# A change to a kernel

A Trainium2 kernel in raw Bass. Each change is traced through the code before it is run; then its result is given, and at the end why.

## The inputs

From the reference program:

~~~python
D_MODEL = 1024
BATCH = 1
SEQ = 512
DEPTH = 2
N_MIXERS = 2
HEAD_DIM = 64
A_Q_HEADS = 12
A_KV_HEADS = 4
A_GROUP = A_Q_HEADS // A_KV_HEADS
WINDOW = 128
BLOCK = 128
SPAN = BLOCK + 2 * WINDOW
B_HEADS = 12
GRID_W = 64
NB_ROWS_MAX = 8
NB_COLS = 16
MEM_HEADS = 4
MEM_LEN = 256
N_BUCKETS = 32
MAX_DISTANCE = 128
D_FF = -(-8 * D_MODEL // (3 * 256)) * 256
RMS_EPS = 1e-6
A_IN = (A_Q_HEADS + 2 * A_KV_HEADS + MEM_HEADS) * HEAD_DIM
B_IN = (3 * B_HEADS + MEM_HEADS) * HEAD_DIM
MIX_WIDTH = (A_Q_HEADS + MEM_HEADS) * HEAD_DIM
NEG = -1e30
DEPTH_2 = 1
CHUNK = 64
RWKV_HEAD_DIM = 64
RWKV_WIDTH = D_MODEL
RWKV_HEADS = RWKV_WIDTH // RWKV_HEAD_DIM
CONV_WIDTH = D_MODEL
CONV_KERNEL = 31
DECAY_LORA = D_MODEL // 16
A_LORA = D_MODEL // 16
V_LORA = D_MODEL // 32
G_LORA = D_MODEL // 8
D_FF_2 = -(-8 * D_MODEL // (3 * 256)) * 256
N_IN_COLS = 3 * RWKV_WIDTH + 2 * CONV_WIDTH + 2 * D_MODEL
LN_EPS = 1e-5
GN_EPS = 64e-5
_drawn_inputs = setup_inputs
def setup_inputs(seed=0):
    out = dict(first_inputs(seed))
    for name, value in second_inputs(seed + 1).items():
        if name != "x":
            out[name + "_2"] = value
    return out
def setup_inputs(seed=0):
    import zlib
    import numpy as np
    out = dict(_drawn_inputs(seed))
    spreads = {}
    factors = {'sink_a': 8.0,
     'post_ffn_norm_2': 3.04,
     'decay_w1_2': 3.373,
     'decay_w2_2': 3.676,
     'gn_w_2': 4.063,
     'gn_b_2': 48.262,
     'conv_b_2': 8.0,
     'conv_ln_b_2': 36.916,
     'conv_ln_w_2': 5.798}
    for name, (base, spread) in spreads.items():
        noise = np.random.default_rng([zlib.crc32(name.encode()), seed]).standard_normal(out[name].shape)
        drawn = base * np.exp(spread * noise) if base else spread * noise
        out[name] = __import__('jax').numpy.asarray(drawn.astype(out[name].dtype))
    for name, factor in factors.items():
        out[name] = (out[name] * factor).astype(out[name].dtype)
    return out
~~~

## The kernel

This version passes the check below. Parts that the changes do not touch are left out, as marked.

~~~python
import numpy as np
import concourse.bass as bass
from concourse import mybir
from contextlib import ExitStack
P = 128
D = 1024
KD = D // P
TOK = 512
NT = TOK // P
HD = 64
HEADS = 12
MEM = 256
# ... lines 13 to 16 left out
C = 64
# ... lines 18 to 78 left out
M_STRICT, M_INCL, M_UP, M_LOW, M_EYE = 0, 1, 2, 3, 9
class Panel:
    def __init__(self, src, kc, scale=None, split=False):
        self.src, self.kc, self.scale, self.split = src, kc, scale, split
# ... lines 83 to 86 left out
def build(nc, t, out, scratch):
# ... lines 88 to 91 left out
    with ctx:
# ... lines 93 to 96 left out
        sg = Signals()
        base = 16512
        cursor = [base]
        def at(name, shape, offset, dt=f32):
            return nc.alloc_sbuf_tensor_at(name, shape, dt, offset=offset)
# ... lines 102 to 107 left out
        head_ones = take("head_ones", [P, P])
# ... lines 109 to 115 left out
        head_stat = take("head_stat", [P, 2, 2, 16])
# ... lines 117 to 128 left out
        lora_g = at("lora_g", [P, TOK], o + 6144)
# ... lines 130 to 138 left out
        h_hi = take("h_hi", [P, KD, TOK], f32r)
        h_lo = take("h_lo", [P, KD, TOK], f32r)
        h_sq = at("h_sq", [P, KD, TOK], h_off + 16384)
        h_out = at("h_out", [P, KD, TOK], h_off)
        big = cursor[0]
        unit = 16384
# ... lines 145 to 151 left out
        q_wide = at("q_wide", [P, 2, KD, TOK], h_off)
# ... lines 153 to 170 left out
        mem_in = at("mem_in", [P, 2, D], big + unit)
        vec_rows = at("vec_rows", [P, 4, P], big + unit + 8192)
        memT = at("memT", [P, KD, MEM], big + 2 * unit)
        mem_sq = at("mem_sq", [P, KD, MEM], big + 2 * unit + 8192)
        mem_t = at("mem_t", [P, KD, MEM], big + 3 * unit)
        u_r, u_k, u_v, u_w, u_kk, u_b = (at(f"u_{n}", [P, KD, TOK], big + i * unit)
# ... lines 177 to 182 stand in the diff
                            ("tri", [P, RH, C], h_off + 12288), ("z", [P, RH, C], h_off + 16384),
                            ("lak", [P, RH, C], h_off + 20480), ("xx", [P, 2, RH, C], h_off + 24576),
                            ("mrbk", [P, 2, 2, RH, C], x_off), ("bk", [P, 2, RH, C], x_off + 16384),
                            ("uv", [P, 2, 2, RH, C], big + 3 * unit)):
            wk[n] = at("wk_" + n, shape, o)
        state = at("state", [P, KD, HD], x_off + 24576)
# ... lines 189 to 191 left out
        g2 = at("g2", [P, D], o_mem)
        gate_t = [u_b[:, i, :] for i in range(2)]
        z_t = [z_stage[:, i, :] for i in range(2)]
# ... lines 195 to 197 left out
        ps = ctx.enter_context(nc.psum_tensor("ps", [P, 8, 512], f32))
        def vec(name, c, i=0):
            v = (V0[name] + i) * KD + c
            return vecs[:, v:v + 1]
# ... lines 202 to 249 left out
        for scaled in (0, 1):
            l.panels.append(Panel((t["decay_w1_2"][0].rearrange("(k p) n -> p k n", p=P),
                                   t["a_1_2"][0].rearrange("(k p) n -> p k n", p=P)), KD,
                                  scale=("wa" if scaled else None), split=True))
# ... lines 254 to 266 left out
        L = {}
# ... lines 268 to 276 left out
        last_reader = {}
# ... lines 278 to 280 left out
        used, hi_done, lo_done = sg["panel_used"], sg["w_hi_ready"], sg["w_lo_ready"]
        loaded = [sg[f"raw_loaded{i}"] for i in range(4)]
        bank_free = [sg[f"bank_free{i}"] for i in range(4)]
        hh, hl = sg["h_hi_ready"], sg["h_lo_ready"]
# ... lines 285 to 293 left out
                            u["from"] = (e, qmT[:, tile - 6, :])
# ... lines 295 to 315 left out
                            u["from"] = (e, qT[:, tile, :])
# ... lines 317 to 330 left out
        U = {0: units(0), 1: units(1)}
# ... lines 332 to 337 left out
        loaded_at, count = [], [0] * 4
        for p, pan in enumerate(panels):
# ... lines 340 to 346 stand in the diff
        LEVELS = 5
        def inverse(j):
# ... lines 349 to 374 left out
        def side(block):
            return slice(64 * block, 64 * block + 64)
# ... lines 377 to 391 left out
        def half_out(eng, kind, i, half):
            m = product_at[(kind, i)]
            eng.wait_ge(bank_out[2 * (m % 4) + half], m // 4 + 1)
# ... lines 395 to 399 left out
        while i < len(VECS):
# ... lines 401 to 407 left out
            r0, done = i * KD, 0
# ... lines 409 to 418 left out
        out_s = at("out_s", [P, NT, D], big)
        conv_steps = [(c, s) for c0 in range(0, KD, 2) for s in range(TAPS) for c in (c0, c0 + 1)]
# ... lines 421 to 426 stand in the diff
        EXP_SLOTS = {19: (0, 1), 20: (2, 3), 21: (4, 5), 22: (6, 7)}
        def decay_bank(c):
            return 4 + 2 * (c % 2)
        def scale_by_decay(dve, c):
# ... lines 431 to 437 left out
            nc.vector.scalar_tensor_tensor(u_b[:, c, :], u_b[:, c, :], -1.0, inv, ALU.mult, ALU.mult).then_inc(sg["b_tilde"], 1)
            nc.vector.tensor_tensor(u_k[:, c, :], u_k[:, c, :], inv, ALU.mult).then_inc(sg["k_tilde"], 1)
        @block.sync
        def _(sp):
# ... lines 442 to 444 left out
            for p, pan in enumerate(panels):
# ... lines 446 to 452 left out
                if b == 0:
                    sp.wait_ge(sg["tvec_out"], 16)
                    sp.wait_ge(hl, 16)
# ... lines 456 to 483 left out
                dst = raw[:, p % 4, 0:pan.kc, :]
# ... lines 485 to 496 left out
        def _(pool):
            nxt = [0]
            def split_lo(upto):
                while nxt[0] < min(upto, len(panels)):
                    p = nxt[0]
                    pan = panels[p]
                    src, hi, lo = raw[:, p % 4, 0:pan.kc, :], w_hi[p % 2][:, 0:pan.kc, :], w_lo[p % 2][:, 0:pan.kc, :]
                    k0 = 0
                    if p in in_halves:
                        k0 = 4
                        pool.wait_ge(sg["w_hi_half"], in_halves[p])
                        pool.wait_ge(sg["pair_half"], in_halves[p])
                        nc.gpsimd.tensor_tensor(lo[:, 0:4, :], src[:, 0:4, :], hi[:, 0:4, :].bitcast(f32), ALU.subtract
                                                ).then_inc(sg["w_lo_half"], 1)
                    pool.wait_ge(hi_done, p + 1)
                    if p >= 2:
                        pool.wait_ge(used, p - 1)
                    nc.gpsimd.tensor_tensor(lo[:, k0:, :], src[:, k0:, :], hi[:, k0:, :].bitcast(f32), ALU.subtract
                                            ).then_inc(lo_done, 1)
                    nxt[0] += 1
# ... lines 517 to 529 left out
            def attention(layer):
                b0 = NU * layer
                ul = U[layer]
                def put_sink(i):
                    if i < NU and ul[i]["sink"] is not None:
# ... lines 535 to 537 left out
                        nc.gpsimd.tensor_copy(score[:, i % 4, w:w + 1], ul[i]["sink"]).then_inc(sg["sink_put"], 1)
                def widen(tile):
                    for e in range(2):
                        b, src = ul[8 * tile + 4 * e]["from"]
                        ins = nc.gpsimd.tensor_scalar(q_wide[:, e, tile, :], src, head_ones[:, 64 * b:64 * b + 1], None, ALU.mult)
                    ins.then_inc(sg["q_wide_ready"], 1)
                pool.wait_ge(used, last_reader[2 if layer == 0 else 5])
# ... lines 545 to 552 stand in the diff
                if name == "down1":
                    split_lo(L[name].p1)
                    scale_raw(0, 3)
                    split_lo(L[name].p1 + 1)
                    scale_raw(3, KD)
                split_lo(L[name].p1 + 2)
                added[0] += 1
                for c in range(1, KD):
                    added[0] += 1
                    pool.wait_ge(sg["post_scaled"], added[0])
                    nc.gpsimd.tensor_tensor(x_res[:, c, :], x_res[:, c, :], src[:, c, :], ALU.add
                                            ).then_inc(sg["x_new"], 1)
# ... lines 565 to 571 left out
            add_residual("out1", mix_out)
            split_lo(L["gu1"].p1)
            add_residual("down1", h_out)
            split_lo(lora.p1)
            pool.wait_ge(sg["x_new"], 8 * 5)
# ... lines 577 to 582 stand in the diff
                split_lo(L[n].p1)
            split_lo(L["z"].p0 + 1)
            def b_of(c):
                pool.wait_ge(sg["rk_ready"], c + 1)
# ... lines 587 to 599 stand in the diff
            pool.wait_ge(sg["k_tilde"], KD)
            pool.dma_start(g2[:, :], t["g_2_2"][0]).then_inc(sg["g2_loaded"], 16)
            for j in range(NC // 2):
                for e in range(2):
                    half_out(pool, "labT", j, e)
# ... lines 605 to 614 left out
            for par in range(2):
                pool.wait_ge(sg[f"z_out{par}"], 16 * 3 * KD // 2)
            for c in range(KD):
                pool.dma_start(u_kk[:, c, :], scratch["z"][c]).then_inc(sg["merge_in"], 16)
                pool.dma_start(u_w[:, c, :], scratch["z"][KD + c]).then_inc(sg["merge_in"], 16)
                pool.dma_start(u_b[:, c, :], scratch["conv"][c]).then_inc(sg["merge_in"], 16)
            pool.dma_start(x_res[:, :, :], scratch["x"]).then_inc(sg["x_in_again"], 16)
            for c in range(KD):
                split_lo(L["rwkv_out"].p0 + c + 2)
                pool.wait_ge(sg["z_sig"], 2 * (c + 1))
                nc.gpsimd.tensor_tensor(u_b[:, c, :], u_b[:, c, :], u_w[:, c, :], ALU.mult).then_inc(sg["conv_gated"], 1)
# ... lines 626 to 632 stand in the diff
        def _(act):
            nxt = [0]
            n = {"std": 0, "sq": 0, "ffn": 0}
# ... lines 636 to 640 left out
            def split_hi(upto):
                while nxt[0] < min(upto, len(panels)):
                    p = nxt[0]
                    pan = panels[p]
                    if pan.scale == "g":
                        act.wait_ge(sg["raw_scaled_g"], 1)
                    act.wait_ge(loaded[p % 4], loaded_at[p])
                    if p >= 2:
                        act.wait_ge(used, p - 1)
                    k0 = 0
                    if p in in_halves:
                        k0 = 4
                        assert halves[0] == in_halves[p]
                    nc.scalar.activation(w_hi[p % 2][:, k0:pan.kc, :], raw[:, p % 4, k0:pan.kc, :],
                                         ACT.Copy).then_inc(hi_done, 1)
                    nxt[0] += 1
            halves = [0]
            def split_hi_half(name):
                p = L[name].p0 + 2
                halves[0] += 1
                assert halves[0] == in_halves[p]
                if panels[p].scale == "wa":
                    act.wait_ge(sg["raw_scaled"], 1)
                act.wait_ge(loaded[p % 4], loaded_at[p])
                act.wait_ge(sg["pair_half"], halves[0])
                nc.scalar.activation(w_hi[p % 2][:, 0:4, :], raw[:, p % 4, 0:4, :], ACT.Copy).then_inc(sg["w_hi_half"], 1)
            def groups(name):
                l = L[name]
                for i in range(l.groups):
                    last = l.p0 + (i + 1) * l.per_group
                    split_hi(last + 1)
                    act.wait_ge(used, last)
                    if not (name in BEFORE_NORM and i == l.groups - 1):
                        split_hi(last + 2)
                    yield i, (l.g0 + i) % 4
            def copy_out(name, dst, scale=1.0):
                for i, b in groups(name):
                    nc.scalar.activation(dst(i), ps[:, b, 0:dst(i).free_size()], ACT.Copy,
                                         scale=scale).then_inc(bank_free[b], 1)
# ... lines 680 to 697 left out
            def high(version, src, gain=None, width=TOK):
                for c in range(KD):
                    act.wait_ge(sg["t_ready"], n["t"] + c + 1)
                    nc.scalar.activation(h_hi[:, c, 0:width], src[:, c, 0:width], ACT.Copy,
                                         scale=(gain(c) if gain else 1.0)).then_inc(hh, 1)
                n["t"] += KD
            n["t"] = 0
            def prenorm_late(version, x_count, gain, name, permuted=False):
                act.wait_ge(used, last_reader[version - 1])
                for c in range(KD):
# ... lines 708 to 712 left out
                    nc.scalar.activation(hi, x, ACT.Copy, scale=gain(c)).then_inc(hh, 1)
# ... lines 714 to 718 left out
            def evac_squares(name, dst, sq, permuted=False):
                for i, b in groups(name):
                    src, d, q = ps[:, b, :], dst[:, i, :], sq[:, i, :]
                    if permuted:
                        src = src.rearrange("p (c r) -> p r c", r=GRID_R)
                        d, q = (v.rearrange("p (r c) -> p r c", c=GRID_C) for v in (d, q))
                    nc.scalar.activation(q, src, ACT.Square).then_inc(sg["post_sq"], 1)
                    nc.scalar.activation(d, src, ACT.Copy).then_inc(bank_free[b], 1)
                    if i == 5:
                        nc.scalar.activation(eps[:, 7:8], eps[:, 0:1], ACT.Sqrt)
                split_hi(L[name].p1 + 2)
            def ffn(tag):
                for i, b in groups("gu" + tag):
                    f = i // 2
                    if i % 2 == 0:
                        n["ffn"] += 1
                        freed(act, L["gu" + tag].g0 + i)
                        nc.scalar.activation(silu[:, f % 2, :], silu[:, f % 2, :], ACT.Silu).then_inc(sg["silu_ready"], 1)
                        if i == 0:
                            split_hi(L["gu" + tag].p0 + 6)
                    else:
                        act.wait_ge(sg["hid_ready"], n["ffn"])
                        nc.scalar.activation(hid_hi[:, f, :], hid[:, f % 2, :], ACT.Copy).then_inc(sg["hid_hi_ready"], 1)
                evac_squares("down" + tag, h_out, h_sq)
                std()
# ... lines 744 to 749 stand in the diff
                    if i >= 3:
                        act.wait_ge(sg["pv_done"], b0 + i - 2)
# ... lines 752 to 755 left out
                    else:
                        for j, m in enumerate(rows):
                            last = nc.scalar.activation(pT[0:m, i % 3, j * P:(j + 1) * P],
                                                        ps[0:m, 3 + i % 3, j * P:(j + 1) * P], ACT.Copy)
                    last.then_inc(sg["pt_ready"], 1)
                    if i % 8 == 5 and i > 8:
                        output(i // 8 - 1)
                def output(tile):
# ... lines 764 to 769 stand in the diff
                    if i % 8 == 0 and i >= 16:
                        act.wait_ge(sg["o_norm"], 8 * layer + u["tile"] - 1)
# ... lines 772 to 786 left out
            def values(name, width=TOK):
                def turned(c):
# ... lines 789 to 794 left out
                    else:
                        dst = vtok[:, 0:NT, c0:c0 + P] if name == "v0" else mv[:, int(name[2]), :, c0:c0 + P]
                        last = nc.scalar.activation(dst, ps[:, bank, 0:width], ACT.Copy)
                    last.then_inc(sg["v_placed"], 1)
                for c, b in groups(name):
                    if name in ("mv0", "mv1"):
                        nc.scalar.activation(v_chunk[c % 2][:, 0:width], ps[:, b, 0:width], ACT.Copy).then_inc(bank_free[b], 1)
# ... lines 802 to 807 left out
            for dst, src in vec_loads:
                act.dma_start(dst, src).then_inc(sg["vec_loaded"], 16)
# ... lines 810 to 825 left out
            for c in range(KD):
                nc.scalar.activation(h_hi[:, c, 0:MEM], mem_t[:, c, :], ACT.Copy,
                                     scale=vec("norm_mem", c, 1)).then_inc(hh, 1)
# ... lines 829 to 879 left out
            for i, b in groups("conv_in"):
# ... lines 881 to 885 left out
            for i, b in groups("rkv"):
                which, c = RKV_ORDER[i // KD], i % KD
                nc.scalar.activation((u_r, u_k, u_v)[which][:, c, :], ps[:, b, :], ACT.Copy,
                                     scale=omu[:, which, c:c + 1]).then_inc(sg["rkv_own_part"], 1)
# ... lines 890 to 929 left out
            def beside(i):
                if i == 2:
                    mean()
                if i == 5:
                    for c in range(KD):
                        act.wait_ge(sg["conv_centered"], c + 1)
                        nc.scalar.activation(u_w[:, c, :], u_kk[:, c, :], ACT.Square).then_inc(sg["conv_sq"], 1)
# ... lines 937 to 949 left out
                if i == max(W_SLOTS):
                    act.wait_ge(sg["rk_sums"], KD)
                    nc.scalar.activation(rk_stat, ps[:, 7, 0:8 * KD], ACT.Copy).then_inc(sg["rk_kept"], 1)
# ... lines 953 to 958 left out
            act.wait_ge(used, last_reader[8])
# ... lines 960 to 964 left out
            for par in range(2):
                act.wait_ge(sg[f"z_out{par}"], 16 * 3 * KD // 2)
            for m, (kind, i) in enumerate(products):
                for half in range(2):
                    bank = 2 * (m % 4) + half
                    if kind == "ys" and half == 0:
                        act.wait_ge(sg["product_done"], 2 * m + 1)
                        nc.scalar.activation(u_r[:, :, i * C:(i + 1) * C], ps[:, bank, :].rearrange("p (c n) -> p c n", n=C),
                                             ACT.Copy).then_inc(bank_out[bank], 1)
                    if kind in ("v", "bk", "triT", "lv", "u") or (kind == "tri" and half == 1):
                        act.wait_ge(sg["product_done"], 2 * m + half + 1)
# ... lines 976 to 982 stand in the diff
                if c >= 2 and c < KD + 2:
# ... lines 984 to 1003 stand in the diff
            for i in range(NT):
                act.wait_ge(sg["out_t"], i + 1)
                nc.scalar.activation(out_s[:, i, 0:512], ps[:, i, :], ACT.Copy).then_inc(sg["out_ready0"], 1)
        @block.vector
        def _(dve):
# ... lines 1009 to 1030 left out
            def low(version, src, gain=None, width=TOK):
                for c in range(KD):
                    dve.wait_ge(hh, KD * version + c + 1)
                    a, hi, lo = src[:, c, 0:width], h_hi[:, c, 0:width].bitcast(f32), h_lo[:, c, 0:width]
                    if gain:
                        nc.vector.scalar_tensor_tensor(lo, a, gain(c), hi, ALU.mult, ALU.subtract).then_inc(hl, 1)
                    else:
                        nc.vector.tensor_tensor(lo, a, hi, ALU.subtract).then_inc(hl, 1)
            def x_low_of_chunk(gain, c):
                dve.wait_ge(sg["x_hi_ready"], c + 1)
                nc.vector.scalar_tensor_tensor(x_lo[:, c, :], x_res[:, c, :], gain(c), x_hi[:, c, :].bitcast(f32),
                                               ALU.mult, ALU.subtract).then_inc(sg["x_lo_ready"], 1)
            def low_of_chunk(version, src, gain, c, permuted=False):
                if version == "x":
                    return x_low_of_chunk(gain, c)
                dve.wait_ge(hh, KD * version + c + 1)
# ... lines 1047 to 1110 left out
            def ffn(post, version, gain, tag):
                prenorm_late(post, version, gain)
                l = L["gu" + tag]
                def low_of(f):
                    dve.wait_ge(sg["hid_hi_ready"], n["hid"] + f + 1)
                    nc.vector.tensor_tensor(hid_lo[:, f, :], hid[:, f % 2, :], hid_hi[:, f, :].bitcast(f32),
                                            ALU.subtract).then_inc(sg["hid_lo_ready"], 1)
                for f in range(KF):
                    g = l.g0 + 2 * f
                    dve.wait_ge(used, l.p0 + 2 * f + 1)
                    nc.vector.tensor_tensor(silu[:, f % 2, :], ps[:, g % 4, :], spread_s[:, :], ALU.mult
                                            ).then_inc(bank_free[g % 4], 1)
                    n["gate"] += 1
                    if f >= 1:
                        low_of(f - 1)
                    dve.wait_ge(used, l.p0 + 2 * f + 2)
                    nc.vector.tensor_tensor(hid[:, f % 2, :], ps[:, (g + 1) % 4, :], spread_s[:, :], ALU.mult
                                            ).then_inc(bank_free[(g + 1) % 4], 1)
                    freed(dve, g + 1)
                    dve.wait_ge(sg["silu_ready"], n["gate"])
                    nc.vector.tensor_tensor(hid[:, f % 2, :], hid[:, f % 2, :], silu[:, f % 2, :], ALU.mult
                                            ).then_inc(sg["hid_ready"], 1)
                low_of(KF - 1)
                n["hid"] += KF
            def attention(layer):
                b0 = NU * layer
                v0 = 3 if layer == 0 else 6
                ul = U[layer]
                def normalise(tile):
# ... lines 1140 to 1142 left out
                    nc.vector.tensor_tensor(tok_out[:, k, :, :], ps[:, 6 + k, :].rearrange("p (u d) -> p u d", d=HD),
                                            row_sum[:, k, :].unsqueeze(2).broadcast_to([P, 8, HD]), ALU.mult
                                            ).then_inc(sg["o_norm"], 1)
                def output(tile):
# ... lines 1147 to 1152 stand in the diff
                    dve.wait_ge(sg["s_done"], b0 + i + 1)
                    if i >= 4:
# ... lines 1155 to 1186 left out
            for c in range(KD):
                nc.vector.tensor_tensor(mem_t[:, c, :], memT[:, c, :], ps[:, 5, 0:MEM], ALU.mult
                                        ).then_inc(sg["t_ready"], 1)
# ... lines 1190 to 1252 left out
                    nc.vector.tensor_tensor(h_sq[:, c, :], x_res[:, c, :], ps[:, 5, :], ALU.mult).then_inc(sg["t_ready"], 1)
# ... lines 1254 to 1260 left out
            def conv(count):
# ... lines 1262 to 1360 left out
            for par in range(2):
                dve.wait_ge(sg[f"z_out{par}"], 16 * 3 * KD // 2)
            nc.vector.memset(state[:, :, :], 0.0).then_inc(sg["state_clear"], 1)
# ... lines 1364 to 1367 left out
            dve.wait_ge(sg["state_clear"], 1)
            for m, (kind, i) in enumerate(products):
                for half in range(2):
# ... lines 1371 to 1373 left out
                    if kind in ("labT", "lakT", "mr", "tri_first", "z"):
                        dve.wait_ge(sg["product_done"], 2 * m + half + 1)
                        mk, dst = {"labT": (M_STRICT, wk["lab_eye"][:, half::2, :]), "lakT": (M_STRICT, wk["lak"][:, half::2, :]),
                                   "tri_first": (M_LOW, wk["tri"][:, hs, :])}.get(kind, (None, None))
                        if kind == "mr":
                            mk, dst = M_INCL, wk["mrbk"][:, i[0] % 2, i[1], half::2, :]
                        if kind == "z":
                            mk, dst = M_LOW + i[1], wk["z"][:, hs, :]
                        nc.vector.tensor_tensor(dst, heads(bank, whole), mask(mk, whole), ALU.mult).then_inc(bank_out[bank], 1)
# ... lines 1383 to 1394 left out
                    elif kind == "bonus":
                        dve.wait_ge(sg["product_done"], 2 * m + half + 1)
                        v = u_v[:, 2 * i + half, :]
                        nc.vector.tensor_tensor(v, v, ps[:, bank, :], ALU.mult).then_inc(bank_out[bank], 1)
                    elif kind == "ys" and half == 1:
                        dve.wait_ge(sg["product_done"], 2 * m + 2)
# ... lines 1401 to 1406 stand in the diff
                    dve.wait_ge(sg["y_sums"], c + 1)
                    nc.vector.scalar_tensor_tensor(u_r[:, c, :], ps[:, 4 + c % 2, :], -1.0 / HD, u_r[:, c, :], ALU.mult,
                                                   ALU.add).then_inc(sg["y_centered"], 1)
                if 2 <= c < KD + 2:
                    k = c - 2
                    dve.wait_ge(sg["y_std"], k + 1)
                    if k >= 2:
                        dve.wait_ge(sg["y_spread"], k - 1)
                    nc.vector.reciprocal(head_stat[:, k % 2, 1, 0:8], head_stat[:, k % 2, 0, 0:8]).then_inc(sg["y_rec"], 1)
                if c >= 4:
# ... lines 1417 to 1430 stand in the diff
                dve.wait_ge(sg["z_sig"], 2 * c + 1)
                nc.vector.tensor_tensor(u_kk[:, c, :], ps[:, g % 4, :], u_kk[:, c, :], ALU.mult
                                        ).then_inc(bank_free[g % 4], 1)
# ... lines 1434 to 1441 stand in the diff
                nc.vector.tensor_copy(out_s[:, i - NT, 512:1024], ps[:, i, :]).then_inc(sg["out_ready1"], 1)
        @block.tensor
        def _(pe):
# ... lines 1445 to 1479 left out
            def operand(name, l, k, i, q):
# ... lines 1481 to 1485 left out
                if l.version is not None:
# ... lines 1487 to 1492 stand in the diff
                    pe.wait_ge(sg["hid_hi_ready"], n["hid"] + f + 1)
                    pe.wait_ge(sg["hid_lo_ready"], n["hid"] + f + 1)
                return hid_hi[:, f, :], hid_lo[:, f, :]
            def three(g, p, k, a, width, first, end):
# ... lines 1497 to 1501 left out
            def first_two(name):
# ... lines 1503 to 1505 left out
                pe.wait_ge(hi_done, l.p0 + 2)
                pe.wait_ge(lo_done, l.p0 + 2)
                for k in range(KD):
                    for i in range(2):
                        last = three(l.g0 + i, l.p0 + i, k, operand(name, l, k, i, 0), TOK, k == 0, k == KD - 1)
                        if k == KD - 1:
# ... lines 1512 to 1521 stand in the diff
                        freed(pe, g - 4)
                    for q in range(l.per_group):
                        p = l.p0 + i * l.per_group + q
                        pan = panels[p]
                        if p in in_halves:
                            pe.wait_ge(sg["w_hi_half"], in_halves[p])
                            pe.wait_ge(sg["w_lo_half"], in_halves[p])
                        else:
                            pe.wait_ge(hi_done, p + 1)
                            pe.wait_ge(lo_done, p + 1)
                        for k in range(pan.kc):
                            if within and k == 4 and i in within:
                                within[i]()
                            if p in in_halves and k == 4:
                                pe.wait_ge(hi_done, p + 1)
                                pe.wait_ge(lo_done, p + 1)
                            last = three(g, p, k, operand(name, l, k, i, q), width, q == 0 and k == 0,
                                         q == l.per_group - 1 and k == pan.kc - 1)
                        last.then_inc(used, 1)
                    if between and i in between:
                        between[i]()
# ... lines 1543 to 1545 left out
            def attention(layer):
                b0 = NU * layer
                v0 = 3 if layer == 0 else 6
                ul = U[layer]
                all_freed(f"qm{layer}")
                pe.wait_ge(sg["v_placed"], V_FIRST[("v1", "end")[layer]])
                def to_channels(tile):
                    k = tile % 2
                    pe.wait_ge(sg["o_norm"], 8 * layer + tile + 1)
# ... lines 1555 to 1559 left out
                for i in range(NU + 4):
                    if i < NU:
                        u = ul[i]
                        if i >= 3:
# ... lines 1564 to 1571 stand in the diff
                    if 0 <= k < NU:
                        u = ul[k]
# ... lines 1574 to 1581 left out
                    if k >= 0:
                        u = ul[k]
                        pe.wait_ge(sg["pt_ready"], b0 + k + 1)
                        if k % 8 == 0 and u["tile"] >= 2:
                            pe.wait_ge(hl, KD * v0 + u["tile"] - 1)
# ... lines 1587 to 1606 left out
            def ffn(tag):
                project_late("gu" + tag)
                project("down" + tag)
                n["hid"] += KF
                residual(h_sq)
# ... lines 1612 to 1755 left out
            project("z", between={i: (lambda i=i: beside(i)) for i in range(2 * KD)})
            project("conv_out", between={i: (lambda i=i: beside(2 * KD + i)) for i in range(KD)})
            pe.wait_ge(*reader[0])
# ... lines 1759 to 1765 stand in the diff
            def tokens(j, cb):
                return slice((2 * j + cb) * C, (2 * j + cb + 1) * C)
            for m, (kind, i) in enumerate(products):
                banks = (2 * (m % 4), 2 * (m % 4) + 1)
                if kind in ("v", "bk", "labT", "lakT", "mr", "x"):
# ... lines 1771 to 1778 stand in the diff
                            dst = ps[:, banks[e], c * C:(c + 1) * C]
                            if kind == "v":
                                work = [(1 - cb, u_v[rows, c, tokens(i, cb)], masks[rows, M_EYE, :]) for cb in range(2)]
                            elif kind == "bk":
# ... lines 1783 to 1798 left out
                for half in range(2):
# ... lines 1800 to 1850 left out
                    else:
# ... lines 1852 to 1862 left out
                        for h in range(RH):
                            c, e = h // 2, h % 2
                            dst = ps[side(e), bank, c * C:(c + 1) * C]
# ... lines 1866 to 1868 left out
                            else:
                                last = nc.tensor.matmul(dst, wk["uv"][:, j % 2, cb, h, :], wk["mrbk"][:, j % 2, cb, h, :],
                                                        start=False, stop=(c == KD - 1))
                    last.then_inc(sg["product_done"], 1)
            for m in range(len(products) - 4, len(products)):
# ... lines 1874 to 1880 stand in the diff
                    if c >= 2:
                        pe.wait_ge(sg["y_centered"], c - 1)
                    nc.tensor.matmul(ps[:, 4 + c % 2, :], head_ones[:, :], u_r[:, c, :], start=True, stop=True
                                     ).then_inc(sg["y_sums"], 1)
                if 2 <= c < KD + 2:
                    k = c - 2
                    pe.wait_ge(sg["y_sq"], k + 1)
# ... lines 1888 to 1894 stand in the diff
                    k = c - 3
                    pe.wait_ge(sg["y_rec"], k + 1)
                    if k >= 2:
                        pe.wait_ge(sg["y_scaled"], k - 1)
# ... lines 1899 to 1913 stand in the diff
            all_freed("down2")
# ... lines 1915 to 1928 left out
def kernel(**inputs):
# ... lines 1930 to 1945 left out
    scratch = {}
    for name, shape in (("tvec", (HEADS, 16, 512)), ("rpb_rows", (16, 8 * (HEADS * 8 * 31 + 16) + 16)), ("x", (P, KD, TOK)), ("z", (2 * KD, P, TOK)),
                        ("conv", (KD, P, TOK))):
        scratch[name] = nc.dram_tensor("scratch_" + name, shape, f32, kind="Internal").ap()
# ... lines 1950 to 1953 left out
~~~

## The check

Each version is built for the chip and then run in the instruction-level simulator with its race detector on. The run must end, and the outputs must be finite and agree with the reference within bounds. A version can fail by a data race, a semaphore race, a deadlock, NaN or inf, wrong values, a read of memory that it has not written, or a refusal by the build. The simulator fills memory that was never written with NaN and refuses most reads of bytes that still belong to an earlier tile.

## Change 1, to the kernel above

~~~diff
--- before.py
+++ after.py
@@ -177,6 +177,8 @@
                                          for i, n in enumerate(("r", "k", "v", "w", "kk", "b")))
         x_hi = at("x_hi", [P, KD, TOK], big, f32r)
         x_lo = at("x_lo", [P, KD, TOK], big + unit, f32r)
+        m_hi = at("m_hi", [P, KD, TOK], big, f32r)
+        m_lo = at("m_lo", [P, KD, TOK], big + 2 * unit, f32r)
         ro = big + 6 * unit
         wk = {}
         for n, shape, o in (("lab_eye", [P, RH, C], h_off), ("triT", [P, 2, RH, C], h_off + 4096),
@@ -340,7 +342,7 @@
             count[p % 4] += 32 if pan.split else 16
             loaded_at.append(count[p % 4])
         lora = L["lora"]
-        PAIRED = ("gu0", "q1", "gu1", "lora", "gu2")
+        PAIRED = ("gu0", "q1", "gu1", "lora", "rwkv_out", "gu2")
         in_halves = {L[name].p0 + 2: i + 1 for i, name in enumerate(PAIRED)}
         def freed(eng, g):
             eng.wait_ge(bank_free[g % 4], g // 4 + 1)
@@ -421,6 +423,10 @@
         BEFORE_NORM = ("out0", "down0", "out1", "down1", "out2", "down2")
         T_KK = KD * 2
         T_GATE = T_KK + KD
+        r0 = L["rwkv_out"].g0
+        GATE_BANKS = [(r0 + 2 + i) % 4 for i in range(2)]
+        Y_SQ_BANKS = (6, r0 % 4)
+        Y_SPREAD_BANKS = ((r0 + 1) % 4, 7)
         KS = 10
         NP = KD // 2
         W_SLOTS = {17: (0, 1, 2), 18: (3, 4, 5), 19: (6, 7)}
@@ -545,8 +551,10 @@
                 for g in range(L[f"qm{layer}"].g0 + L[f"qm{layer}"].groups - 4, L[f"qm{layer}"].g0 + L[f"qm{layer}"].groups):
                     freed(pool, g)
                 for i in range(NU):
-                    if i % 8 == 0:
-                        widen(i // 8)
+                    if i == 4:
+                        widen(1)
+                    if i % 8 == 4 and i // 8 + 2 < 8:
+                        widen(i // 8 + 2)
                     put_sink(i)
             added = [0]
             def add_residual(name, src):
@@ -577,6 +585,7 @@
             pool.dma_start(scratch["x"], x_res[:, :, :]).then_inc(sg["x_out"], 16)
             pool.dma_start(wa2[0:64, :], t["decay_w2_2"][0]).then_inc(sg["w2a2_loaded"], 16)
             pool.dma_start(wa2[64:128, :], t["a_2_2"][0]).then_inc(sg["w2a2_loaded"], 16)
+            split_lo(L["conv_in"].p0 + 4)
             pool.wait_ge(sg["x_out"], 16)
             pool.dma_start(starts[:, :], t["chunk_starts"]).then_inc(sg["starts_loaded"], 16)
             for n in ("conv_in", "rkv"):
@@ -587,13 +596,13 @@
                 nc.gpsimd.tensor_tensor(u_b[:, c, :], u_b[:, c, :], u_kk[:, c, :], ALU.mult).then_inc(sg["b_ready"], 1)
             for i in range(3 * KD):
                 split_lo(L["z"].p0 + i + 2)
-                freed(pool, L["z"].g0 + i)
-                dst = scratch["z"][i] if i < 2 * KD else scratch["conv"][i - 2 * KD]
-                pool.dma_start(dst, z_t[i % 2]).then_inc(sg[f"z_out{i % 2}"], 16)
                 p = i - KS - 4
                 if 0 <= p < NP:
                     for c in (2 * p, 2 * p + 1):
                         b_of(c)
+                freed(pool, L["z"].g0 + i)
+                dst = scratch["z"][i] if i < 2 * KD else scratch["conv"][i - 2 * KD]
+                pool.dma_start(dst, z_t[i % 2]).then_inc(sg[f"z_out{i % 2}"], 16)
             split_lo(L["rwkv_out"].p0 + 2)
             pool.wait_ge(sg["w_sig"], KD)
             pool.wait_ge(sg["b_tilde"], KD)
@@ -626,7 +635,7 @@
             split_lo(L["rwkv_out"].p1)
             split_lo(L["out2"].p1)
             pool.wait_ge(sg["x_in_again"], 16)
-            add_residual("out2", u_r)
+            add_residual("out2", u_b)
             split_lo(L["gu2"].p1)
             add_residual("down2", h_out)
         @block.scalar
@@ -744,6 +753,12 @@
             def attention(layer):
                 b0 = NU * layer
                 ul = U[layer]
+                def widen_first(e):
+                    b, src = ul[4 * e]["from"]
+                    for g in range(L[f"qm{layer}"].g0 + L[f"qm{layer}"].groups - 4, L[f"qm{layer}"].g0 + L[f"qm{layer}"].groups):
+                        freed(act, g)
+                    nc.scalar.activation(q_wide[:, e, 0, :], src, ACT.Copy, scale=head_ones[:, 64 * b:64 * b + 1]
+                                         ).then_inc(sg["q_first"], 1)
                 def out_of(i):
                     u = ul[i]
                     act.wait_ge(sg["t_done"], b0 + i + 1)
@@ -764,6 +779,7 @@
                     act.wait_ge(sg["o_t"], 8 * layer + tile + 1)
                     nc.scalar.activation(h_hi[:, tile, :], ps[:, 6 + tile % 2, :], ACT.Copy).then_inc(hh, 1)
                 act.wait_ge(used, last_reader[2 if layer == 0 else 5])
+                widen_first(1)
                 for i, u in enumerate(ul):
                     b = i % 4
                     total = row_sum[:, u["tile"] % 2, 2 * u["blk"] + u["e"]:2 * u["blk"] + u["e"] + 1]
@@ -976,7 +992,7 @@
                         for dst, src in parts(kind, half, i, bank):
                             ins = nc.scalar.activation(dst, src, ACT.Copy)
                         ins.then_inc(bank_out[bank], 1)
-            for c in range(KD + 3):
+            for c in range(KD + 5):
                 if c < KD:
                     act.wait_ge(sg["y_centered"], c + 1)
                     nc.scalar.activation(u_k[:, c, :], u_r[:, c, :], ACT.Square).then_inc(sg["y_sq"], 1)
@@ -984,20 +1000,25 @@
                     act.wait_ge(sg["y_sq_sums"], c - 1)
                     if c >= 4:
                         act.wait_ge(sg["y_rec"], c - 3)
-                    nc.scalar.activation(head_stat[:, c % 2, 0, 0:8], ps[:, (6, 2)[c % 2], 0:8], ACT.Sqrt,
+                    nc.scalar.activation(head_stat[:, c % 2, 0, 0:8], ps[:, Y_SQ_BANKS[c % 2], 0:8], ACT.Sqrt,
                                          scale=1.0 / HD, bias=eps[:, 2:3]).then_inc(sg["y_std"], 1)
+                if c >= 5:
+                    act.wait_ge(sg["t_ready"], n["t"] + c - 4)
+                    nc.scalar.activation(h_hi[:, c - 5, :], u_r[:, c - 5, :], ACT.Copy).then_inc(hh, 1)
+            n["t"] += KD
+            split_hi_half("rwkv_out")
             act.wait_ge(sg["merge_in"], 16 * 3 * KD)
             for c in range(KD):
-                act.wait_ge(sg["t_ready"], n["t"] + c + 1)
-                nc.scalar.activation(h_hi[:, c, :], u_r[:, c, :], ACT.Copy).then_inc(hh, 1)
+                if c == 5:
+                    split_hi(L["rwkv_out"].p0 + 4)
                 for gate in (u_kk, u_w):
                     nc.scalar.activation(gate[:, c, :], gate[:, c, :], ACT.Sigmoid).then_inc(sg["z_sig"], 1)
+            act.wait_ge(hl, KD * 11)
+            for c, b in groups("rwkv_out"):
+                act.wait_ge(sg["t_ready"], n["t"] + c + 1)
+                nc.scalar.activation(m_hi[:, c, :], u_kk[:, c, :], ACT.Copy).then_inc(hh, 1)
             n["t"] += KD
-            for i, b in groups("rwkv_out"):
-                pass
-            act.wait_ge(used, last_reader[10])
-            high(11, u_kk)
-            evac_squares("out2", u_r, u_k)
+            evac_squares("out2", u_b, u_k)
             std()
             prenorm_late(12, 40, lambda c: vec("pre_ffn_norm_2", c), "gu2")
             ffn("2")
@@ -1147,6 +1168,12 @@
                     dve.wait_ge(hh, KD * v0 + tile + 1)
                     nc.vector.tensor_tensor(h_lo[:, tile, :], ps[:, 6 + tile % 2, :],
                                             h_hi[:, tile, :].bitcast(f32), ALU.subtract).then_inc(hl, 1)
+                dve.wait_ge(used, last_reader[2 if layer == 0 else 5])
+                for g in range(L[f"qm{layer}"].g0 + L[f"qm{layer}"].groups - 4, L[f"qm{layer}"].g0 + L[f"qm{layer}"].groups):
+                    freed(dve, g)
+                side0, src = ul[0]["from"]
+                nc.vector.tensor_scalar(q_wide[:, 0, 0, :], src, head_ones[:, 64 * side0:64 * side0 + 1], None, ALU.mult
+                                        ).then_inc(sg["q_first"], 1)
                 sinks_put = 0
                 for i, u in enumerate(ul):
                     b = i % 4
@@ -1401,6 +1428,14 @@
                         link(nc.vector.tensor_tensor(state[:, :, :], state[:, :, :], heads(bank, whole), ALU.add))
                         nc.vector.tensor_tensor(state[:, :, :], state[:, :, :], decay_end[:, :, i:i + 1].broadcast_to([P, KD, HD]),
                                                 ALU.mult).then_inc(bank_out[bank], 1)
+            def low_of_y(c):
+                dve.wait_ge(hh, KD * 10 + c + 1)
+                nc.vector.tensor_tensor(h_lo[:, c, :], u_r[:, c, :], h_hi[:, c, :].bitcast(f32), ALU.subtract
+                                        ).then_inc(hl, 1)
+            def low_of_merged(c):
+                dve.wait_ge(hh, KD * 11 + c + 1)
+                nc.vector.tensor_tensor(m_lo[:, c, :], u_kk[:, c, :], m_hi[:, c, :].bitcast(f32), ALU.subtract
+                                        ).then_inc(hl, 1)
             product_out(dve, "ys", NC - 1)
             for c in range(KD + 4):
                 if c < KD:
@@ -1417,14 +1452,16 @@
                     k = c - 4
                     y = u_r[:, k, :]
                     dve.wait_ge(sg["y_spread"], k + 1)
-                    nc.vector.scalar_tensor_tensor(y, y, vec("gn_w_2", k), ps[:, (3, 7)[k % 2], :], ALU.mult, ALU.mult
+                    nc.vector.scalar_tensor_tensor(y, y, vec("gn_w_2", k), ps[:, Y_SPREAD_BANKS[k % 2], :], ALU.mult, ALU.mult
                                                    ).then_inc(sg["y_scaled"], 1)
                     dve.wait_ge(sg["y_scaled"], k + 1)
                     product_out(dve, "bonus", k // 2)
                     link(nc.vector.scalar_tensor_tensor(y, u_v[:, k, :], vec("gn_b_2", k), y, ALU.add, ALU.add))
                     dve.wait_ge(sg["gate_done"], k + 1)
-                    nc.vector.tensor_tensor(y, y, ps[:, k % 2, :], ALU.mult).then_inc(sg["t_ready"], 1)
-            low(10, u_r)
+                    nc.vector.tensor_tensor(y, y, ps[:, GATE_BANKS[k % 2], :], ALU.mult).then_inc(sg["t_ready"], 1)
+                if c >= 5:
+                    low_of_y(c - 5)
+            low_of_y(KD - 1)
             for c in range(KD):
                 g = L["rwkv_out"].g0 + c
                 dve.wait_ge(used, L["rwkv_out"].p0 + c + 1)
@@ -1434,8 +1471,10 @@
                 freed(dve, g)
                 dve.wait_ge(sg["conv_gated"], c + 1)
                 nc.vector.tensor_tensor(u_kk[:, c, :], u_kk[:, c, :], u_b[:, c, :], ALU.add).then_inc(sg["t_ready"], 1)
-            low(11, u_kk)
-            ffn(("out2", u_r, u_k, lambda c: vec("post_mix_norm_2", c)), 12, lambda c: vec("pre_ffn_norm_2", c), "2")
+                if c:
+                    low_of_merged(c - 1)
+            low_of_merged(KD - 1)
+            ffn(("out2", u_b, u_k, lambda c: vec("post_mix_norm_2", c)), 12, lambda c: vec("pre_ffn_norm_2", c), "2")
             residual(("down2", h_out, h_sq, lambda c: vec("post_ffn_norm_2", c)))
             for i in range(NT, 2 * NT):
                 dve.wait_ge(sg["out_t"], i + 1)
@@ -1487,6 +1526,8 @@
                     if i == 0:
                         pe.wait_ge(hh, KD * l.version + k + 1)
                         pe.wait_ge(hl, KD * l.version + k + 1)
+                    if name == "out2":
+                        return m_hi[:, k, :], m_lo[:, k, :]
                     return h_hi[:, k, :], h_lo[:, k, :]
                 f = DOWN_SPLIT[q] + k
                 if i == 0:
@@ -1512,10 +1553,12 @@
                             last.then_inc(used, 1)
                         if k == 3 and i == 0:
                             last.then_inc(sg["pair_half"], 1)
-            def project(name, width=TOK, between=None, within=None):
+            def project(name, width=TOK, between=None, within=None, gates_read=None):
                 l = L[name]
                 if name in PAIRED:
                     first_two(name)
+                if gates_read:
+                    pe.wait_ge(*gates_read)
                 for i in range(2 if name in PAIRED else 0, l.groups):
                     g = l.g0 + i
                     if g >= 4:
@@ -1564,8 +1607,10 @@
                             pe.wait_ge(sg["max_done"], b0 + i - 2)
                             if ul[i - 3]["bias"] is None:
                                 pe.wait_ge(sg["exp_done"], b0 + i - 2)
-                        if i % 8 == 0:
-                            pe.wait_ge(sg["q_wide_ready"], 8 * layer + u["tile"] + 1)
+                        if i == 0:
+                            pe.wait_ge(sg["q_first"], 2 * layer + 2)
+                        elif i % 8 == 0:
+                            pe.wait_ge(sg["q_wide_ready"], 7 * layer + u["tile"])
                         nc.tensor.matmul(ps[:, i % 3, 0:u["w"]], u["q"], u["k"], start=True, stop=True
                                          ).then_inc(sg["s_done"], 1)
                     k = i - 3
@@ -1759,7 +1804,6 @@
             pe.wait_ge(sg["w_sig"], KD)
             pe.wait_ge(sg["b_tilde"], KD)
             pe.wait_ge(sg["k_tilde"], KD)
-            pe.wait_ge(sg["state_clear"], 1)
             all_freed("conv_out")
             def tile_of(h):
                 return slice((h % 8) * C, (h % 8 + 1) * C)
@@ -1771,8 +1815,10 @@
                     if m >= 4:
                         for bank in banks:
                             pe.wait_ge(bank_out[bank], m // 4)
-                    if kind == "x" and i:
-                        half_out(pe, "ys", i - 1, 1)
+                    if kind == "x":
+                        pe.wait_ge(sg["state_clear"], 1)
+                        if i:
+                            half_out(pe, "ys", i - 1, 1)
                     for c in range(KD):
                         for e in range(2):
                             rows = side(e)
@@ -1874,7 +1920,7 @@
                 product_out(pe, *products[m])
             pe.wait_ge(sg["g2_loaded"], 16)
             def gate(c):
-                nc.tensor.matmul(ps[:, c % 2, :], g2[:, c * P:(c + 1) * P], lora_g[:, :], start=True, stop=True
+                nc.tensor.matmul(ps[:, GATE_BANKS[c % 2], :], g2[:, c * P:(c + 1) * P], lora_g[:, :], start=True, stop=True
                                  ).then_inc(sg["gate_done"], 1)
             for c in range(KD + 3):
                 if c < KD:
@@ -1888,7 +1934,7 @@
                     if k >= 2:
                         pe.wait_ge(sg["y_std"], k - 1)
                     for j in range(NT):
-                        last = nc.tensor.matmul(ps[:, (6, 2)[k % 2], 2 * j:2 * j + 2], u_k[:, k, j * P:(j + 1) * P], head_ones[:, 0:P:HD],
+                        last = nc.tensor.matmul(ps[:, Y_SQ_BANKS[k % 2], 2 * j:2 * j + 2], u_k[:, k, j * P:(j + 1) * P], head_ones[:, 0:P:HD],
                                                 start=True, stop=True)
                     last.then_inc(sg["y_sq_sums"], 1)
                 if c >= 3:
@@ -1899,15 +1945,16 @@
                     for j in range(NT):
                         for e in range(2):
                             last = nc.tensor.matmul(
-                                ps[side(e), (3, 7)[k % 2], j * P:(j + 1) * P],
+                                ps[side(e), Y_SPREAD_BANKS[k % 2], j * P:(j + 1) * P],
                                 head_stat[:, k % 2, 1, 2 * j + e:2 * j + e + 1].broadcast_to([P, HD]),
                                 ident[:, :], start=True, stop=True)
                     last.then_inc(sg["y_spread"], 1)
                     if k >= 2:
                         pe.wait_ge(sg["t_ready"], T_GATE + k - 1)
                     gate(k)
-            pe.wait_ge(sg["t_ready"], T_GATE + KD)
-            project("rwkv_out")
+            pe.wait_ge(sg["y_std"], KD)
+            pe.wait_ge(sg["y_scaled"], KD - 1)
+            project("rwkv_out", gates_read=(sg["t_ready"], T_GATE + KD))
             project("out2")
             residual(u_k)
             ffn("2")
~~~

### Trace

1. Inventory, in diff order.
- `m_hi` at `big`, `m_lo` at `big + 2 * unit`, over `u_r` and `u_v`.
- `rwkv_out` joins `PAIRED`: index 5, with gu2 at 6.
- Bank tuples derived from `r0 = L["rwkv_out"].g0`.
- Pool widens tiles 1..7 only, and earlier.
- Extra `split_lo(L["conv_in"].p0 + 4)`.
- `b_of` moves ahead of the z DMA.
- out2 lands in `u_b`.
- Act and DVE each widen half of tile 0 (`q_first`).
- Act's y loop runs to KD+5 and makes `h_hi`; then half split, sigmoids, `m_hi`.
- DVE interleaves `low_of_y` and `low_of_merged`.
- PE: out2 reads `m_hi`/`m_lo`; `gates_read`; `q_first` wait; `state_clear` moves to kind "x"; new banks; new waits before `rwkv_out`.

2. `m_hi` covers `u_r`. Could Act overwrite y before it is read? `act.wait_ge(hl, KD * 11)` needs 88, which DVE reaches only after `low_of_y(7)`, and that waits hh 88, Act's own last `h_hi` copy. PE's y_sums reads precede through y_centered. `m_lo` covers `u_v`; its last reader shown is DVE's gn_b add, ahead of `low_of_merged` on DVE and ordered by t_ready, gate products and the `hh` wait. Both names are written before PE's out2 read: group 0 waits `hh` and `hl` at 88+k+1. This closes.

3. Paired panel, p = p0+2. Act left conv_out's groups with `split_hi(last+2)`, so panels below p0+2 are done. `split_hi_half` then takes halves to 5 = `in_halves[p]` and waits pair_half 5, raised by PE at k==3, i==0 of `first_two`. PE needs hh 88 and hl 88 for its first group's k = 7: hh 88 is issued before Act blocks, and hl 88 needs nothing from Act after that. Pool at c=1 does panel p0+2: it waits w_hi_half 5, then pair_half 5, then hi_done p0+3. Act supplies that at sigmoid c==5, where used p0+1 and p0+2 come from `first_two`. No sigmoid before c==5 needs Pool beyond merge_in, already issued. No cycle.

4. Merge loop, c=0: Act `split_hi(p0+2)`, used p0+1, `split_hi(p0+3)`, then t_ready n+1. DVE's add needs conv_gated 1, and Pool needs lo of p0+1 and `z_sig` 2, which Act's sigmoids before this loop give. Middle c=4: Act has split through p0+5 before waiting; Pool's `split_lo(p0+6)` handles panel p0+5, hi_done p0+6, used p0+4, all available. Last c=7: Pool's panel p0+8 (out2's first) needs hi_done p0+9, which Act's `split_hi(last+2)` of trip 6 gives before that trip's t_ready wait. DVE at c waits hh 88+c for `low_of_merged(c-1)`, made by Act's previous trip. This runs through.

5. The y loop. Act c=5: squares y 5, std 3, then t_ready n+1, made by DVE at trip 4. DVE trip 5: centre 5, reciprocal 3, t_ready of k=1, then `low_of_y(0)` waits hh 81, Act's trip 5. Act's trip 5 needs y_sq_sums 4 from PE trip 5, whose earlier gate(1) has no t_ready wait. Trip 8: Act needs t_ready n+4 from DVE trip 7; DVE waits hh 84. Last: Act c=12 copies chunk 7 after t_ready n+8; DVE's trailing `low_of_y(7)` waits hh 88. Counts match. `h_hi`/`h_lo` overlay the wk buffers, but the first t_ready follows gate_done from PE, behind every product.

6. Banks: r0, r0+1, r0+2, r0+3 modulo 4 are the four low banks, and y_sums uses 4 and 5, with 6 and 7 left: all distinct. `first_two` writes r0 and r0+1. Bank r0 holds odd y_sq, last k=7, read by Act before y_std 8: waited. Bank r0+1 holds even spreads, last k=6, read before y_scaled 7: waited as KD-1. Groups 2 and 3 take the gate banks, and `gates_read` waits T_GATE+KD before them. Readers on Act and DVE use the same tuples. The Trainium skill's PSUM page says two engines must not be on one bank and quadrant at once; these waits satisfy it.

7. out2 into `u_b`: do DVE adds or Pool gating still read it? out2 group 0 ends only after hl 96, which follows add 7, which follows conv_gated 8. `add_residual` and DVE use the same `u_b`. Later hid writes, wherever they lie, follow gu2 matmuls, which follow the x_new additions.

8. Tile 0. `q_wide[:,0,0]` and `[:,1,0]` overlay chunk 0 of `h_hi` and `h_lo`. Both writers wait `used` for the last reader and the last four bank releases, which cover q evacuations. `q_first` rises by 2 per layer; PE waits 2 and then 4, full totals, so increment order between engines is immaterial. The activation scale is a [P,1] operand, legal. Pool: i=4 gives tiles 1 and 2, i=12 tile 3, i=44 tile 7, i=52 none: seven per layer. PE waits 7*layer+tile. PE at i=8 needs tile 1, before Pool's put_sink(4). Output writes a tile's `h_hi` only after that tile's scores.

9. `b_of` before the DMA of slot i: can it starve slot i+2's z buffer? Panel z.p0+i+2 is split only in Pool's next trip in either order, so PE could not reach slot i+2 before `b_of` returned anyway. The extra conv_in split needs groups 0 and 1, plus Act's group 0 evacuation; its full waits are left out, but w2a2 and x_out transfers are already issued.

10. `state_clear`: does the move expose an unordered product? `state` is first read for "x", where the wait now stands. The early products rely on w_sig, b_tilde, k_tilde and conv_out releases, kept in place. Act and DVE wait z_out themselves before their evacuations. DVE work after k_tilde and before the memset is left out; the printed lines show none touching banks 4 to 7 or `u_w`.

11. Weighing. No printed access is unordered and no wait count is short. The riskiest new access is `m_hi` over `u_r`, closed by the `hl` wait at KD*11; next is `first_two` reusing y banks, closed by y_std KD and y_scaled KD-1. Remaining doubt sits in the hidden lines around `state_clear`. The forecast is a pass.

Verdict before the run: it passes the check (chance of passing: 77 in 100).

### Result

The version passed the check. It also gave the right result on a Trainium2 chip.

## Why change 1 passed

A near version failed with a data race:

~~~text
PsumBankConflict: PSUM bank conflict (core 0): Activation READ(ps) and the earlier PE WRITE(ps) both use PSUM bank 2, partitions 0-31, and nothing orders them: the earlier instruction is PE instruction #10930 and engine Activation is only synchronized with PE instructions through #10921.
Prior Instruction I-22436 :  PE Matmult out=[dt.float32@ps_set+1024:[[4096, 128], [1, 512]]] in=[dt.float32@lora_g_67_set:[[512, 128], [1, 512]], dt.float32@g2_139_set:[[1024, 128], [1, 128]]] start_tensor_calc=True stop_tensor_calc=True tile_size=(128, 128) tile_position=(0, 0)  update:S[gate_done]++1
[cut]
~~~

From that version to this one (the hunks that bear on the fault; one other is left out):

~~~diff
--- before.py
+++ after.py
@@ -424,6 +424,8 @@
         T_KK = KD * 2
         T_GATE = T_KK + KD
-        GATE_BANKS = [(L["rwkv_out"].g0 + 2 + i) % 4 for i in range(2)]
-        print("gate banks", GATE_BANKS)
+        r0 = L["rwkv_out"].g0
+        GATE_BANKS = [(r0 + 2 + i) % 4 for i in range(2)]
+        Y_SQ_BANKS = (6, r0 % 4)
+        Y_SPREAD_BANKS = ((r0 + 1) % 4, 7)
         KS = 10
         NP = KD // 2
@@ -999,9 +1001,9 @@
                     if c >= 4:
                         act.wait_ge(sg["y_rec"], c - 3)
-                    nc.scalar.activation(head_stat[:, c % 2, 0, 0:8], ps[:, (6, 2)[c % 2], 0:8], ACT.Sqrt,
+                    nc.scalar.activation(head_stat[:, c % 2, 0, 0:8], ps[:, Y_SQ_BANKS[c % 2], 0:8], ACT.Sqrt,
                                          scale=1.0 / HD, bias=eps[:, 2:3]).then_inc(sg["y_std"], 1)
-            for c in range(KD):
-                act.wait_ge(sg["t_ready"], n["t"] + c + 1)
-                nc.scalar.activation(h_hi[:, c, :], u_r[:, c, :], ACT.Copy).then_inc(hh, 1)
+                if c >= 5:
+                    act.wait_ge(sg["t_ready"], n["t"] + c - 4)
+                    nc.scalar.activation(h_hi[:, c - 5, :], u_r[:, c - 5, :], ACT.Copy).then_inc(hh, 1)
             n["t"] += KD
             split_hi_half("rwkv_out")
@@ -1451,5 +1453,5 @@
                     y = u_r[:, k, :]
                     dve.wait_ge(sg["y_spread"], k + 1)
-                    nc.vector.scalar_tensor_tensor(y, y, vec("gn_w_2", k), ps[:, (3, 7)[k % 2], :], ALU.mult, ALU.mult
+                    nc.vector.scalar_tensor_tensor(y, y, vec("gn_w_2", k), ps[:, Y_SPREAD_BANKS[k % 2], :], ALU.mult, ALU.mult
                                                    ).then_inc(sg["y_scaled"], 1)
                     dve.wait_ge(sg["y_scaled"], k + 1)
@@ -1933,5 +1935,5 @@
                         pe.wait_ge(sg["y_std"], k - 1)
                     for j in range(NT):
-                        last = nc.tensor.matmul(ps[:, (6, 2)[k % 2], 2 * j:2 * j + 2], u_k[:, k, j * P:(j + 1) * P], head_ones[:, 0:P:HD],
+                        last = nc.tensor.matmul(ps[:, Y_SQ_BANKS[k % 2], 2 * j:2 * j + 2], u_k[:, k, j * P:(j + 1) * P], head_ones[:, 0:P:HD],
                                                 start=True, stop=True)
                     last.then_inc(sg["y_sq_sums"], 1)
@@ -1944,5 +1946,5 @@
                         for e in range(2):
                             last = nc.tensor.matmul(
-                                ps[side(e), (3, 7)[k % 2], j * P:(j + 1) * P],
+                                ps[side(e), Y_SPREAD_BANKS[k % 2], j * P:(j + 1) * P],
                                 head_stat[:, k % 2, 1, 2 * j + e:2 * j + e + 1].broadcast_to([P, HD]),
                                 ident[:, :], start=True, stop=True)
@@ -1952,5 +1954,5 @@
                     gate(k)
             pe.wait_ge(sg["y_std"], KD)
-            pe.wait_ge(sg["y_scaled"], KD)
+            pe.wait_ge(sg["y_scaled"], KD - 1)
             project("rwkv_out", gates_read=(sg["t_ready"], T_GATE + KD))
             project("out2")
~~~

The most fragile place is the bank plan of the y loop. Moving the gates to `GATE_BANKS` lets `first_two("rwkv_out")` write banks r0 and r0+1 early, but nothing orders a gate product after Act's square root of the same trip.

The near version left `(6, 2)` for the y squares. Its message gives the gate output at `ps_set+1024`. At 512 fp32 per bank this is bank 2, which Act reads on odd trips. Act knows PE only through #10921. Eight spread matmuls (4 × 2) fit between it and gate #10930, so #10921 is likely the last `y_sq_sums` matmul. That pairing puts an even gate on bank 2, hence r0 % 4 = 0 (inferred).

`Y_SQ_BANKS = (6, r0 % 4)` and `Y_SPREAD_BANKS = ((r0 + 1) % 4, 7)` make squares, spreads, gates and the y sums on banks 4 and 5 disjoint. The kernel before the change was protected by keeping gates on 0 and 1.

The reuse by `first_two` is held by `y_std` at KD and `y_scaled` at KD - 1; the later groups are held by `gates_read`.

The deciding rule, in the message and on the Trainium skill's PSUM page, is that two engines on one bank and quadrant must be ordered. The near version on a chip: not run.

The trace in hindsight. The forecast was right. Step 6 decided it: it found the four low banks distinct with 6 and 7, and matched the last readers to `y_std` 8 and `y_scaled` 7. It did not spell out that a gate follows the same trip's square sums without waiting for Act, which is the order that the near run exposes. The counts of steps 3 to 5 (88, 81, 84, five for `in_halves`) and the seven widened tiles of step 8 recount correctly. Steps 9 and 10 rested partly on left-out lines: the full waits of the `conv_in` split, and the DVE work before the `state` memset. The simulator pass settles both doubts for the checker; the chip result was also right.

To carry over. When a change moves one product to other PSUM banks inside a software-pipelined loop, list every bank live in the same trip, and check that each reader on another engine is ordered before the next TensorE write to its bank.
